# A change to a kernel

A Trainium2 kernel in Tile for eight cores. Each change is traced through the code before it is run; then its result is given, and at the end why.

## The inputs

From the reference program:

~~~python
D_MODEL = 2048
BATCH = 1
SEQ = 256
DEPTH = 2
N_A_LAYERS = DEPTH // 2
N_B_LAYERS = DEPTH - N_A_LAYERS
GDN_HEADS = 16
GDN_DK = 128
GDN_DV = 128
GDN_QK_WIDTH = GDN_HEADS * GDN_DK
GDN_V_WIDTH = GDN_HEADS * GDN_DV
GDN_CONV_CH = 2 * GDN_QK_WIDTH + GDN_V_WIDTH
GDN_PROJ = GDN_CONV_CH + GDN_V_WIDTH + 2 * GDN_HEADS
CONV_WIDTH = 4
CHUNK = 64
GDN_EPS = 1e-6
DIFF_HEADS = 16
DIFF_DK = D_MODEL // DIFF_HEADS // 2
DIFF_DV = 2 * DIFF_DK
DIFF_Q_WIDTH = 2 * DIFF_HEADS * DIFF_DK
DIFF_V_WIDTH = DIFF_HEADS * DIFF_DV
Q_BLOCK = 128
SUBLN_EPS = 1e-5
D_FF = 4 * D_MODEL
ALPHA = (2 * DEPTH) ** 0.25
BETA = (8 * DEPTH) ** -0.25
LN_EPS = 1e-5
kernel_name = "yoco_gdn_diffattn_hybrid"
_drawn_inputs = setup_float32
def setup_float32(seed: int = 0) -> dict:
    key = jax.random.key(0)
    ks = jax.random.split(key, 16)
    nrm = lambda k, shape, scale: jax.random.normal(k, shape, jnp.float32) * scale
    x = nrm(ks[0], (BATCH, SEQ, D_MODEL), 1.0)
    gdn_w_in = nrm(ks[1], (N_A_LAYERS, D_MODEL, GDN_PROJ), D_MODEL ** -0.5)
    gdn_conv_w = nrm(ks[2], (N_A_LAYERS, CONV_WIDTH, GDN_CONV_CH), CONV_WIDTH ** -0.5)
    gdn_a_log = jnp.log(jax.random.uniform(ks[3], (N_A_LAYERS, GDN_HEADS), jnp.float32, 1.0, 16.0))
    dt = jnp.exp(jax.random.uniform(ks[4], (N_A_LAYERS, GDN_HEADS), jnp.float32, math.log(1e-3), math.log(1e-1)))
    gdn_dt_bias = dt + jnp.log(-jnp.expm1(-dt))
    gdn_norm_w = 1.0 + nrm(ks[5], (N_A_LAYERS, GDN_DV), 0.02)
    gdn_w_out = nrm(ks[6], (N_A_LAYERS, GDN_V_WIDTH, D_MODEL), GDN_V_WIDTH ** -0.5 * BETA)
    diff_w_q = nrm(ks[7], (N_B_LAYERS, D_MODEL, DIFF_Q_WIDTH), D_MODEL ** -0.5)
    diff_lambda = nrm(ks[8], (N_B_LAYERS, 4, DIFF_DK), 0.1)
    diff_subln_w = 1.0 + nrm(ks[9], (N_B_LAYERS, DIFF_DV), 0.02)
    diff_w_o = nrm(ks[10], (N_B_LAYERS, DIFF_V_WIDTH, D_MODEL), DIFF_V_WIDTH ** -0.5 * BETA)
    shared_w_kv = nrm(ks[11], (D_MODEL, DIFF_Q_WIDTH + DIFF_V_WIDTH), D_MODEL ** -0.5)
    mlp_w_up = nrm(ks[12], (DEPTH, D_MODEL, D_FF), D_MODEL ** -0.5)
    mlp_w_down = nrm(ks[13], (DEPTH, D_FF, D_MODEL), D_FF ** -0.5 * BETA)
    ln_g = 1.0 + nrm(ks[14], (DEPTH, 2, D_MODEL), 0.02)
    ln_b = nrm(ks[15], (DEPTH, 2, D_MODEL), 0.02)
    return {"x": x, "gdn_w_in": gdn_w_in, "gdn_conv_w": gdn_conv_w, "gdn_a_log": gdn_a_log,
            "gdn_dt_bias": gdn_dt_bias, "gdn_norm_w": gdn_norm_w, "gdn_w_out": gdn_w_out,
            "diff_w_q": diff_w_q, "diff_lambda": diff_lambda, "diff_subln_w": diff_subln_w,
            "diff_w_o": diff_w_o, "shared_w_kv": shared_w_kv, "mlp_w_up": mlp_w_up,
            "mlp_w_down": mlp_w_down, "ln_g": ln_g, "ln_b": ln_b}
def setup_float32(seed=0):
    import zlib
    import numpy as np
    out = dict(_drawn_inputs(seed))
    spreads = {}
    factors = {'gdn_norm_w': 8.0, 'diff_subln_w': 21.499}
    for name, (base, spread) in spreads.items():
        noise = np.random.default_rng([zlib.crc32(name.encode()), seed]).standard_normal(out[name].shape)
        drawn = base * np.exp(spread * noise) if base else spread * noise
        out[name] = __import__('jax').numpy.asarray(drawn.astype(out[name].dtype))
    for name, factor in factors.items():
        out[name] = (out[name] * factor).astype(out[name].dtype)
    return out
def setup_inputs():
    return {k: jnp.asarray(v).astype(jnp.bfloat16) for k, v in setup_float32(0).items()}
~~~

## The kernel

This version passes the check below.

~~~python
import math
import ml_dtypes
import numpy as np
import concourse.bass as bass
from concourse import mybir
BF = mybir.dt.bfloat16
F32 = mybir.dt.float32
ACT = mybir.ActivationFunctionType
ALU = mybir.AluOpType
AX = mybir.AxisListType
P = 128
KT = 16
ALPHA = 4.0 ** 0.25
LN_EPS = 1e-5
GDN_EPS = 1e-6
SUBLN_EPS = 1e-5
LAMBDA_INIT = 0.8 - 0.6 * math.exp(-0.3)
ALL = ("core_a", "core_b", "hbm")
GROUPS = [list(range(8))]
def input_shard_spec():
    return {
        "gdn_w_out": (None, None, ALL),
        "diff_w_q": (None, None, ALL),
        "diff_w_o": (None, None, ALL),
        "mlp_w_up": (None, None, ALL),
        "mlp_w_down": (None, ALL, None),
        "ln_g": (None, None, ALL),
        "ln_b": (None, None, ALL),
        "gdn_a_log": (None, ALL),
        "gdn_dt_bias": (None, ALL),
    }
def _constants():
    i = np.arange(P)
    lv = np.zeros((P, 7, P), np.float32)
    for n in range(7):
        b = 1 << n
        jj, ii = i[:, None], i[None, :]
        lv[:, n, :] = (jj // (2 * b) == ii // (2 * b)) & (ii % (2 * b) >= b) & (jj % (2 * b) < b)
    triu = (i[:, None] <= i[None, :]).astype(np.float32)
    ident = np.eye(P, dtype=np.float32)
    neg = np.where(i[None, :] <= i[:, None], 0.0, -1e30).astype(np.float32)
    bf = np.concatenate([lv.reshape(P, 7 * P), triu, ident, neg], axis=1).astype(ml_dtypes.bfloat16)
    f32 = np.concatenate([triu, ident], axis=1).astype(np.float32)
    return bf, f32
def kernel(tc, ins, outs):
    nc = tc.nc
    out = outs[0]
    cbf_np, cf_np = _constants()
    cbf_d = nc.inline_tensor(cbf_np, name="cbf_table")
    cf_d = nc.inline_tensor(cf_np, name="cf_table")
    pid = nc.sync.partition_id()
    from contextlib import ExitStack
    ET = mybir.EngineType
    SYNC = mybir.DependencyInfo(mybir.DependencyClass.Sync, mybir.DependencyReason.DATA)
    with ExitStack() as st:
        const = st.enter_context(tc.sbuf_pool(name="const", bufs=1))
        wpool = st.enter_context(tc.sbuf_pool(name="w", bufs=11))
        recv = st.enter_context(tc.sbuf_pool(name="recv", bufs=1))
        pmm = st.enter_context(tc.psum_pool(name="pmm", bufs=4))
        psm = st.enter_context(tc.psum_pool(name="psm", bufs=4))
        gst = st.enter_context(ExitStack())
        gp = gst.enter_context(tc.sbuf_pool(name="gdn", bufs=1))
        def mm_tile(dt=F32, cols=512):
            return pmm.tile([P, cols], dt, name="mm")
        def sm_tile(dt=F32, cols=512):
            return psm.tile([P, cols], dt, name="sm")
        hist = []
        def load(eng, o, i, keep=8):
            ins_ = eng.dma_start(out=o, in_=i)
            if keep and len(hist) >= keep:
                tc.add_manual_dep(ins_.ins, hist[-keep].ins.name, SYNC, reason="bounded prefetch")
            hist.append(ins_)
        cbf = const.tile([P, 10 * P], BF, name="cbf")
        identt = const.tile([P, P], BF, name="identt")
        nc.scalar.dma_start(out=identt[:], in_=cbf_d[:, 8 * P:9 * P])
        ident = identt[:]
        xinb = wpool.tile([P, 4096], BF, name="w")
        xin = [xinb[:, h * 2048:(h + 1) * 2048] for h in range(2)]
        for h in range(2):
            for q in range(2):
                load(nc.sync, xin[h][:, q * 1024:(q + 1) * 1024], ins["x"][0, h * P:(h + 1) * P, q * 1024:(q + 1) * 1024])
        w_in = ins["gdn_w_in"][0]
        wab = const.tile([P, KT, 4], BF, name="wab")
        pidv = nc.scalar.partition_id()
        for j in range(2):
            nc.scalar.dma_start(
                out=wab[:, :, 2 * j:2 * j + 2],
                in_=w_in[:, bass.ds(pidv * 2 + (8192 + 16 * j), 2)].rearrange("(k p) c -> p k c", p=P))
        cwn = const.tile([4, 3, 256], BF, name="cwn")
        nc.scalar.dma_start(
            out=cwn[:],
            in_=ins["gdn_conv_w"][0].rearrange("j (s c) -> j s c", s=3)[:, :, bass.ds(pidv * 256, 256)])
        cf = const.tile([P, 2 * P], F32, name="cf")
        nc.gpsimd.dma_start(out=cf[:], in_=cf_d[:, :])
        alog = const.tile([P, 2], BF, name="alog")
        dtb = const.tile([P, 2], BF, name="dtb")
        nc.gpsimd.dma_start(out=alog[:], in_=ins["gdn_a_log"][0, :].partition_broadcast(P))
        nc.gpsimd.dma_start(out=dtb[:], in_=ins["gdn_dt_bias"][0, :].partition_broadcast(P))
        nc.gpsimd.dma_start(out=cbf[:], in_=cbf_d[:, :])
        nw = const.tile([P, P], BF, name="nw")
        sw = const.tile([P, P], BF, name="sw")
        nc.gpsimd.dma_start(out=nw[:], in_=ins["gdn_norm_w"][0, :].partition_broadcast(P))
        nc.gpsimd.dma_start(out=sw[:], in_=ins["diff_subln_w"][0, :].partition_broadcast(P))
        lp = const.tile([P, 4, 64], BF, name="lp")
        nc.gpsimd.dma_start(
            out=lp[:].rearrange("p a b -> p (a b)"),
            in_=ins["diff_lambda"][0].rearrange("a b -> (a b)").partition_broadcast(P))
        lnn = const.tile([8, 256], BF, name="lnn")
        nc.gpsimd.dma_start(out=lnn[0:4, :], in_=ins["ln_g"].rearrange("l s c -> (l s) c"))
        nc.gpsimd.dma_start(out=lnn[4:8, :], in_=ins["ln_b"].rearrange("l s c -> (l s) c"))
        lvmask = cbf[:, 0:7 * P].rearrange("p (l c) -> p l c", l=7)
        triu_b = cbf[:, 7 * P:8 * P]
        negm = cbf[:, 9 * P:10 * P]
        triu_f = cf[:, 0:P]
        ident_f = cf[:, P:2 * P]
        ones_f = const.tile([P, P], F32, name="ones_f")
        nc.vector.memset(ones_f[:], 1.0)
        onesD = const.tile([P, 1], BF, name="onesD")
        nc.vector.memset(onesD[:], 1.0 / 2048.0)
        nhalf = const.tile([P, 4], F32, name="nhalf")
        nc.vector.memset(nhalf[:], -0.5)
        epst = const.tile([P, 2], F32, name="epst")
        nc.vector.memset(epst[:, 0:1], 0.0)
        nc.vector.memset(epst[:, 1:2], LN_EPS / 8.0)
        def load_cols(src, c0, dyn, chunks=4, kt=KT, keep=4):
            t = wpool.tile([P, 4096], BF, name="w")
            v = t[:].rearrange("p (k c) -> p k c", k=kt)
            ncol = 4096 // kt
            s = src[:, bass.ds(pid * ncol + c0, ncol)] if dyn else src[:, c0:c0 + ncol]
            s = s.rearrange("(k p) c -> p k c", p=P)
            step = kt // chunks
            for i in range(chunks):
                load(nc.sync, v[:, i * step:(i + 1) * step, :], s[:, i * step:(i + 1) * step, :], keep)
            return v
        w_k, w_q, w_v, w_z = [load_cols(w_in, 2048 * s, True, keep=8) for s in (1, 0, 2, 3)]
        xown_in = const.tile([P, 2, 256], BF, name="xown_in")
        nc.sync.dma_start(
            out=xown_in[:], in_=ins["x"][0, :, bass.ds(pid * 256, 256)].rearrange("(h p) c -> p h c", p=P))
        w_out = load_cols(ins["gdn_w_out"][0], 0, False)
        up = [[load_cols(ins["mlp_w_up"][0], 256 * c, False) for c in range(4)], None]
        dn = [[load_cols(ins["mlp_w_down"][0], 512 * c, False, kt=8) for c in range(4)], None]
        wkv_k = load_cols(ins["shared_w_kv"], 0, True)
        wq = load_cols(ins["diff_w_q"][0], 0, False)
        wkv_v = load_cols(ins["shared_w_kv"], 2048, True)
        wo = load_cols(ins["diff_w_o"][0], 0, False)
        up[1] = [load_cols(ins["mlp_w_up"][1], 256 * c, False) for c in range(4)]
        dn[1] = [load_cols(ins["mlp_w_down"][1], 512 * c, False, kt=8) for c in range(4)]
        names = ["o", "s1", "x1", "a1", "s2", "x2", "o2", "s3", "x3", "a2", "s4", "fin"]
        alias = {"o2": "o", "x3": "x1", "a2": "a1", "fin": "x2"}
        rb = {}
        for h in range(2):
            for n in names:
                if n in alias:
                    rb[n, h] = rb[alias[n], h]
                    continue
                shp, dt = ([P, 8, 2], F32) if n[0] == "s" else ([P, 8, 256], BF)
                rb[n, h] = recv.tile(shp, dt, name=f"r_{n}{h}")
        cc = st.enter_context(tc.collective(
            replica_groups=GROUPS, shared_outs=[rb[n, h][:] for h in range(2) for n in names if n not in alias],
            sems=len(rb)))
        sem = {key: cc.sems[i] for i, key in enumerate(rb)}
        st.enter_context(tc.manual_schedule(engines={ET.PE, ET.DVE, ET.Activation, ET.Pool}))
        def send(key, src):
            cc.remote_dma_broadcast_einops(rb[key][:], src, remote_sem=sem[key], repeat="R p f -> S p R f")
        def send_a2a(key, src):
            cc.remote_dma_broadcast_einops(rb[key][:], src, remote_sem=sem[key], rearrange="R p S f -> S p R f")
        def recvd(key):
            cc.wait_inc(sem[key], 16, acquire=[rb[key][:]])
            return rb[key]
        ea = const.tile([P, 2], F32, name="ea")
        nc.scalar.activation(ea[:], alog[:], ACT.Exp)
        xT = gp.tile([P, KT, 256], BF, name="xT")
        n = 0
        for h in range(2):
            for g in range(4):
                ps = mm_tile(BF, 1024)
                for q in range(4):
                    k = 4 * g + q
                    nc.tensor.transpose(ps[:, q * P:(q + 1) * P], xin[h][:, k * P:(k + 1) * P], ident)
                cp = nc.vector.tensor_copy if n % 2 else nc.scalar.copy
                cp(xT[:, 4 * g:4 * g + 4, h * P:(h + 1) * P], ps[:, 0:512].rearrange("p (q c) -> p q c", q=4))
                n += 1
        ps = sm_tile(BF, 1024)
        for s in range(3):
            for t in range(2):
                i = 2 * s + t
                nc.tensor.transpose(ps[:, 4 * i:4 * i + 4], cwn[:, s, t * P:(t + 1) * P], ident[0:4, 0:4])
        cw = const.tile([P, 6, 4], F32, name="cw")
        nc.vector.tensor_copy(cw[:].rearrange("p a b -> p (a b)"), ps[:, 0:24])
        diag = gp.tile([P, 6, 4, P], BF, name="diag")
        def make_diag(s):
            for t in range(2):
                for j in range(4):
                    nc.vector.tensor_scalar(diag[:, 2 * s + t, j, :], ident, cw[:, 2 * s + t, j:j + 1], None, op0=ALU.mult)
        make_diag(1)
        gps = sm_tile()
        for h in range(2):
            for k in range(KT):
                nc.tensor.matmul(gps[:, 4 * h:4 * h + 4], xT[:, k, h * P:(h + 1) * P], wab[:, k, :],
                                 start=(k == 0), stop=(k == KT - 1))
        abt = gp.tile([P, 2, 4], F32, name="abt")
        gv = gps[:, 0:8].rearrange("p (h c) -> p h c", h=2)
        nc.vector.tensor_copy(abt[:, :, 0:2], gv[:, :, 0:2])
        nc.vector.tensor_tensor(abt[:, :, 2:4], gv[:, :, 2:4], dtb[:].unsqueeze(1).to_broadcast([P, 2, 2]), op=ALU.add)
        av = abt[:, :, 2:4]
        g4 = [P, 2, 2]
        na = gp.tile(g4, F32, name="na")
        nc.vector.scalar_tensor_tensor(na[:], av, -1.0, av, op0=ALU.mult, op1=ALU.min)
        e_ = gp.tile(g4, F32, name="e_")
        nc.scalar.activation(e_[:], na[:], ACT.Exp)
        l_ = gp.tile(g4, F32, name="l_")
        nc.scalar.activation(l_[:], e_[:], ACT.Ln, bias=1.0)
        spl = gp.tile(g4, F32, name="spl")
        nc.vector.scalar_tensor_tensor(spl[:], av, 0.0, l_[:], op0=ALU.max, op1=ALU.add)
        g = gp.tile([P, 4], F32, name="g")
        nc.vector.scalar_tensor_tensor(g[:].rearrange("p (h c) -> p h c", h=2), spl[:], -1.0,
                                       ea[:].unsqueeze(1).to_broadcast(g4), op0=ALU.mult, op1=ALU.mult)
        tb = gp.tile(g4, F32, name="tb")
        nc.scalar.activation(tb[:], abt[:, :, 0:2], ACT.Tanh, scale=0.5)
        beta = gp.tile([P, 4], F32, name="beta")
        nc.vector.tensor_scalar(beta[:], tb[:].rearrange("p h c -> p (h c)"), 1.0, 0.5, op0=ALU.add, op1=ALU.mult)
        hb = gp.tile([P, 4], F32, name="hb")
        nc.vector.tensor_scalar(hb[:], beta[:], 0.5, None, op0=ALU.mult)
        gq = sm_tile()
        nc.tensor.matmul(gq[:, 0:4], triu_f, g[:], start=True, stop=True)
        nc.tensor.matmul(gq[:, 4:8], ones_f[:], g[:], start=True, stop=True)
        G = gp.tile([P, 8], F32, name="G")
        nc.vector.tensor_copy(G[:], gq[:, 0:8])
        gl = gp.tile([P, 4], F32, name="gl")
        nc.vector.tensor_tensor(gl[:], G[:, 4:8], G[:, 0:4], op=ALU.subtract)
        eg = gp.tile([P, 8], F32, name="eg")
        nc.scalar.activation(eg[:, 0:4], G[:, 0:4], ACT.Exp)
        nc.scalar.activation(eg[:, 4:8], gl[:], ACT.Exp)
        grow = gp.tile([P, 4, P], F32, name="grow")
        nc.vector.tensor_copy(grow[:], g[:].unsqueeze(2).to_broadcast([P, 4, P]))
        gr = sm_tile()
        for u in range(4):
            nc.tensor.matmul(gr[:, u * P:(u + 1) * P], grow[:, u, :], triu_f, start=True, stop=True)
        dec = gp.tile([P, 4, P], F32, name="dec")
        for u in range(4):
            nc.scalar.activation(dec[:, u, :], gr[:, u * P:(u + 1) * P], ACT.Relu, scale=-1.0, bias=G[:, u:u + 1])
        nc.scalar.activation(grow[:], dec[:], ACT.Exp, scale=-1.0)
        mdec = gp.tile([P, 4, P], BF, name="mdec")
        nc.gpsimd.tensor_tensor(mdec[:], grow[:], triu_b.unsqueeze(1).to_broadcast([P, 4, P]), op=ALU.mult)
        pbuf = gp.tile([P, 6, 259], BF, name="pbuf")
        nc.vector.memset(pbuf[:, :, 0:3], 0.0)
        def proj(s, w):
            ps = mm_tile()
            for t in range(2):
                for k in range(KT):
                    nc.tensor.matmul(ps[:, t * 256:(t + 1) * 256], w[:, k, t * P:(t + 1) * P], xT[:, k, :],
                                     start=(k == 0), stop=(k == KT - 1))
                cp = nc.vector.tensor_copy if t else nc.scalar.copy
                cp(pbuf[:, 2 * s + t, 3:259], ps[:, t * 256:(t + 1) * 256])
        sl = {}
        def conv(s):
            ps = mm_tile()
            for h in range(2):
                for hd in range(2):
                    u = 2 * h + hd
                    for j in range(4):
                        nc.tensor.matmul(ps[:, u * P:(u + 1) * P], pbuf[:, 2 * s + hd, h * P + j:h * P + j + P],
                                         diag[:, 2 * s + hd, j, :], start=(j == 0), stop=(j == 3))
            th = gp.tile([P, 512], F32, name="th")
            nc.scalar.activation(th[:], ps[:], ACT.Tanh, scale=0.5)
            t = gp.tile([P, 4, P], BF, name=f"sl{s}")
            nc.vector.scalar_tensor_tensor(t[:].rearrange("p u c -> p (u c)"), th[:], 1.0, ps[:], op0=ALU.add, op1=ALU.mult)
            sl[s] = t
        def sumsq(s, scale, eps, nm):
            ss = gp.tile([P, 4], F32, name="ss" + nm)
            junk = gp.tile([P, 4, P], BF, name="junk")
            for u in range(4):
                if u % 2:
                    nc.vector.scalar_tensor_tensor(junk[:, u, :], sl[s][:, u, :], scale, sl[s][:, u, :],
                                                   op0=ALU.mult, op1=ALU.mult, accum_out=ss[:, u:u + 1])
                else:
                    nc.scalar.activation(junk[:, u, :], sl[s][:, u, :], ACT.Square, scale=scale ** 0.5, accum_out=ss[:, u:u + 1])
            nc.vector.tensor_scalar(ss[:], ss[:], eps, None, op0=ALU.add)
            r = gp.tile([P, 4], F32, name="r" + nm)
            nc.gpsimd.tensor_tensor(r[:], ss[:], nhalf[:], op=ALU.pow)
            return r
        proj(1, w_k)
        conv(1)
        make_diag(0)
        rk = sumsq(1, 1.0, 4 * GDN_EPS, "k")
        rkb = gp.tile([P, 4], F32, name="rkb")
        nc.vector.tensor_tensor(rkb[:], rk[:], beta[:], op=ALU.mult)
        rkx = gp.tile([P, 4], F32, name="rkx")
        kn = gp.tile([P, 4, 2, P], BF, name="kn")
        for u in range(4):
            nc.vector.tensor_scalar(kn[:, u, 0, :], sl[1][:, u, :], rk[:, u:u + 1], None, op0=ALU.mult)
            nc.vector.tensor_scalar(kn[:, u, 1, :], sl[1][:, u, :], rkb[:, u:u + 1], None, op0=ALU.mult)
        nc.vector.tensor_tensor(rkx[:, 0:2], rk[:, 0:2], eg[:, 4:6], op=ALU.mult)
        nc.vector.tensor_tensor(rkx[:, 2:4], rkb[:, 2:4], eg[:, 2:4], op=ALU.mult)
        proj(0, w_q)
        kT = gp.tile([P, 4, 2, P], BF, name="kT")
        tp = sm_tile(BF, 1024)
        for u in range(4):
            for i in range(2):
                nc.tensor.transpose(tp[:, (2 * u + i) * P:(2 * u + i + 1) * P], kn[:, u, i, :], ident)
        kTf = kT[:].rearrange("p u i c -> p (u i c)")
        nc.scalar.copy(kTf[:, 0:512], tp[:, 0:512])
        nc.vector.tensor_copy(kTf[:, 512:1024], tp[:, 512:1024])
        ua = sm_tile()
        for u in range(4):
            nc.tensor.matmul(ua[:, u * P:(u + 1) * P], kT[:, u, 0, :], kT[:, u, 1, :], start=True, stop=True)
        U = gp.tile([P, 4, P], BF, name="U")
        nc.vector.tensor_tensor(U[:].rearrange("p u c -> p (u c)"), ua[:], mdec[:].rearrange("p u c -> p (u c)"), op=ALU.mult)
        Ul = gp.tile([P, 7, 4, P], BF, name="Ul")
        for n in range(7):
            eng = nc.vector if n < 4 else nc.gpsimd
            eng.tensor_tensor(Ul[:, n], U[:], lvmask[:, n, :].unsqueeze(1).to_broadcast([P, 4, P]), op=ALU.mult)
            if n == 0:
                E0 = gp.tile([P, 4, P], BF, name="E0")
                nc.vector.tensor_tensor(E0[:], ident.unsqueeze(1).to_broadcast([P, 4, P]), Ul[:, 0], op=ALU.subtract)
        dps = sm_tile(BF, 1024)
        for u in range(4):
            nc.tensor.transpose(dps[:, u * P:(u + 1) * P], E0[:, u, :], ident)
        D0 = gp.tile([P, 4, P], BF, name="D0")
        nc.scalar.copy(D0[:].rearrange("p u c -> p (u c)"), dps[:, 0:512])
        E = {h: E0[:, 2 * h:2 * h + 2, :] for h in range(2)}
        D = {h: D0[:, 2 * h:2 * h + 2, :] for h in range(2)}
        def flat(ap):
            return ap.rearrange("p u c -> p (u c)")
        def inv_level(n):
            Pm = {}
            for h in range(2):
                pp = sm_tile()
                for d in range(2):
                    nc.tensor.matmul(pp[:, d * P:(d + 1) * P], Ul[:, n, 2 * h + d, :], D[h][:, d, :], start=True, stop=True)
                Pm[h] = gp.tile([P, 2, P], BF, name=f"Pm{h}")
                nc.scalar.copy(flat(Pm[h][:]), pp[:, 0:256])
            for h in range(2):
                de = sm_tile()
                for d in range(2):
                    nc.tensor.matmul(de[:, 256 + d * P:256 + (d + 1) * P], Pm[h][:, d, :], E[h][:, d, :], start=True, stop=True)
                if n < 6:
                    for d in range(2):
                        nc.tensor.matmul(de[:, d * P:(d + 1) * P], E[h][:, d, :], Pm[h][:, d, :], start=True, stop=True)
                E2 = gp.tile([P, 2, P], BF, name=f"E{h}_{n % 2}")
                if n < 6:
                    D2 = gp.tile([P, 2, P], BF, name=f"D{h}_{n % 2}")
                    nc.vector.tensor_tensor(flat(D2[:]), flat(D[h]), de[:, 0:256], op=ALU.subtract)
                    D[h] = D2[:]
                nc.vector.tensor_tensor(flat(E2[:]), flat(E[h]), de[:, 256:512], op=ALU.subtract)
                E[h] = E2[:]
        conv(0)
        inv_level(1)
        rq = sumsq(0, float(P), P * 4 * GDN_EPS, "q")
        proj(2, w_v)
        inv_level(2)
        qn = gp.tile([P, 6, P], BF, name="qn")
        rqe = gp.tile([P, 2], F32, name="rqe")
        nc.vector.tensor_tensor(rqe[:], rq[:, 2:4], eg[:, 2:4], op=ALU.mult)
        for u in range(4):
            nc.vector.tensor_scalar(qn[:, u, :], sl[0][:, u, :], rq[:, u:u + 1], None, op0=ALU.mult)
        for d in range(2):
            nc.vector.tensor_scalar(qn[:, 4 + d, :], sl[0][:, 2 + d, :], rqe[:, d:d + 1], None, op0=ALU.mult)
        make_diag(2)
        inv_level(3)
        tp = sm_tile(BF, 1024)
        for i in range(6):
            nc.tensor.transpose(tp[:, i * P:(i + 1) * P], qn[:, i, :], ident)
        qT = gp.tile([P, 6, P], BF, name="qT")
        nc.scalar.copy(flat(qT[:]), tp[:, 0:768])
        conv(2)
        inv_level(4)
        vb = gp.tile([P, 4, P], BF, name="vb")
        kx = gp.tile([P, 4, P], BF, name="kx")
        for u in range(4):
            nc.vector.tensor_scalar(vb[:, u, :], sl[2][:, u, :], hb[:, u:u + 1], None, op0=ALU.mult)
            nc.vector.tensor_scalar(kx[:, u, :], sl[1][:, u, :], rkx[:, u:u + 1], None, op0=ALU.mult)
        at_ = sm_tile()
        for u in range(4):
            nc.tensor.matmul(at_[:, u * P:(u + 1) * P], kT[:, u, 0, :], qT[:, u, :], start=True, stop=True)
        AT = gp.tile([P, 4, P], BF, name="AT")
        nc.vector.tensor_tensor(flat(AT[:]), at_[:], flat(mdec[:]), op=ALU.mult)
        inv_level(5)
        nwh = const.tile([P, P], BF, name="nwh")
        nc.gpsimd.tensor_scalar(nwh[:], nw[:], 0.5, None, op0=ALU.mult)
        zw = {}
        for h in range(2):
            zps = mm_tile()
            for k in range(KT):
                nc.tensor.matmul(zps[:, 0:256], xT[:, k, h * P:(h + 1) * P], w_z[:, k, :], start=(k == 0), stop=(k == KT - 1))
            zt = gp.tile([P, 256], F32, name=f"zt{h}")
            nc.scalar.activation(zt[:], zps[:, 0:256], ACT.Tanh, scale=0.5)
            nc.vector.scalar_tensor_tensor(zt[:], zt[:], 1.0, zps[:, 0:256], op0=ALU.add, op1=ALU.mult)
            zw[h] = gp.tile([P, 2, P], BF, name=f"zw{h}")
            nc.gpsimd.tensor_tensor(zw[h][:], zt[:].rearrange("p (h c) -> p h c", h=2),
                                    nwh[:].unsqueeze(1).to_broadcast([P, 2, P]), op=ALU.mult)
            if h == 0:
                inv_level(6)
        lpm = const.tile([P, 2, 64], F32, name="lpm")
        nc.gpsimd.tensor_tensor(lpm[:], lp[:, 0::2, :], lp[:, 1::2, :], op=ALU.mult)
        swl = const.tile([P, P], BF, name="swl")
        nc.gpsimd.tensor_scalar(swl[:], sw[:], 1.0 - LAMBDA_INIT, None, op0=ALU.mult)
        def rms_scale(pool, o_ps, zwt, eps, payload):
            junk = pool.tile([P, P], BF, name="rjunk")
            ss = pool.tile([P, 2], F32, name="rss")
            for hd in range(2):
                nc.scalar.activation(junk[:], o_ps[:, hd * P:(hd + 1) * P], ACT.Square,
                                     scale=P ** -0.5, accum_out=ss[:, hd:hd + 1])
            nc.vector.tensor_scalar(ss[:], ss[:], eps, None, op0=ALU.add)
            r = pool.tile([P, 2], F32, name="rrr")
            nc.gpsimd.tensor_tensor(r[:], ss[:], nhalf[:, 0:2], op=ALU.pow)
            og = pool.tile([P, 2, P], BF, name="rog")
            pt = sm_tile(BF, 1024)
            for hd in range(2):
                nc.vector.scalar_tensor_tensor(og[:, hd, :], o_ps[:, hd * P:(hd + 1) * P], r[:, hd:hd + 1],
                                               zwt[:, hd, :], op0=ALU.mult, op1=ALU.mult)
                nc.tensor.transpose(pt[:, hd * P:(hd + 1) * P], og[:, hd, :], ident)
            nc.vector.tensor_copy(payload, pt[:, 0:256])
        vnA, vnB = sm_tile(), mm_tile()
        for d in range(2):
            nc.tensor.matmul(vnA[:, d * P:(d + 1) * P], E[0][:, d, :], vb[:, d, :], start=True, stop=True)
        wp = mm_tile()
        for d in range(2):
            nc.tensor.matmul(wp[:, d * P:(d + 1) * P], kx[:, 2 + d, :], E[1][:, d, :], start=True, stop=True)
        vnew = gp.tile([P, 4, P], BF, name="vnew")
        nc.vector.tensor_copy(flat(vnew[:, 0:2, :]), vnA[:, 0:256])
        nwT = gp.tile([P, 2, P], BF, name="nwT")
        nc.scalar.activation(flat(nwT[:]), wp[:, 0:256], ACT.Copy, scale=-1.0)
        sps = mm_tile()
        for d in range(2):
            nc.tensor.matmul(sps[:, d * P:(d + 1) * P], kx[:, d, :], vnew[:, d, :], start=True, stop=True)
        oA = sm_tile()
        for d in range(2):
            nc.tensor.matmul(oA[:, d * P:(d + 1) * P], AT[:, d, :], vnew[:, d, :], start=True, stop=True)
        S = gp.tile([P, 2, P], BF, name="S")
        nc.scalar.copy(flat(S[:]), sps[:, 0:256])
        payA = gp.tile([P, 256], BF, name="payA")
        for d in range(2):
            nc.tensor.matmul(vnB[:, d * P:(d + 1) * P], E[1][:, d, :], vb[:, 2 + d, :], start=True, stop=False)
            nc.tensor.matmul(vnB[:, d * P:(d + 1) * P], nwT[:, d, :], S[:, d, :], start=False, stop=True)
        nc.vector.tensor_copy(flat(vnew[:, 2:4, :]), vnB[:, 0:256])
        rms_scale(gp, oA, zw[0], GDN_EPS, payA[:])
        send(("o", 0), payA[:])
        oB = mm_tile()
        for d in range(2):
            dst = oB[:, d * P:(d + 1) * P]
            nc.tensor.matmul(dst, AT[:, 2 + d, :], vnew[:, 2 + d, :], start=True, stop=False)
            nc.tensor.matmul(dst, qT[:, 4 + d, :], S[:, d, :], start=False, stop=True)
        payB = gp.tile([P, 256], BF, name="payB")
        rms_scale(gp, oB, zw[1], GDN_EPS, payB[:])
        send(("o", 1), payB[:])
        xo = const.tile([P, 2, 256], BF, name="xo")
        ps = sm_tile(BF, 1024)
        for h in range(2):
            for t in range(2):
                nc.tensor.transpose(ps[:, (2 * h + t) * P:(2 * h + t + 1) * P], xown_in[:, h, t * P:(t + 1) * P], ident)
        nc.vector.tensor_copy(xo[:].rearrange("p h c -> p (h c)"), ps[:, 0:512])
        ps = sm_tile(BF, 1024)
        for t in range(2):
            nc.tensor.transpose(ps[:, 8 * t:8 * t + 8], lnn[:, t * P:(t + 1) * P], ident[0:8, 0:8])
        lnp = const.tile([P, 2, 8], F32, name="lnp")
        nc.vector.tensor_copy(lnp[:].rearrange("p a b -> p (a b)"), ps[:, 0:16])
        lps = const.tile([P, 2], F32, name="lps")
        nc.vector.tensor_reduce(lps[:], lpm[:], axis=AX.X, op=ALU.add)
        lpe = const.tile([P, 2], F32, name="lpe")
        nc.scalar.activation(lpe[:], lps[:], ACT.Exp)
        neglam = const.tile([P, 1], F32, name="neglam")
        nc.vector.tensor_tensor(neglam[:], lpe[:, 1:2], lpe[:, 0:1], op=ALU.subtract)
        nc.vector.tensor_scalar(neglam[:], neglam[:], -LAMBDA_INIT, None, op0=ALU.add)
        gst.close()
        sb = st.enter_context(tc.sbuf_pool(name="sb", bufs=2))
        def ln(h, skey, xkey, l, s, psrc, res, name, keep):
            y = sb.tile([P, 256], BF, name="y")
            nc.vector.scalar_tensor_tensor(y[:], res, ALPHA, psrc, op0=ALU.mult, op1=ALU.add)
            y2 = sb.tile([P, 256], BF, name="y2")
            nc.scalar.activation(y2[:], y[:], ACT.Square)
            sp = sm_tile()
            for c, src in enumerate((y, y2)):
                for t in range(2):
                    nc.tensor.matmul(sp[:, c:c + 1], src[:, t * P:(t + 1) * P], onesD[:], start=(t == 0), stop=(t == 1))
            stt = sb.tile([P, 2], F32, name="stt")
            nc.vector.tensor_tensor(stt[:], sp[:, 0:2], epst[:], op=ALU.add)
            send((skey, h), stt[:])
            yield
            sall = recvd((skey, h))
            mv = sb.tile([P, 2], F32, name="mv")
            nc.vector.tensor_reduce(mv[:], sall[:].rearrange("p r s -> p s r"), axis=AX.X, op=ALU.add)
            nm = sb.tile([P, 1], F32, name="nm")
            nc.vector.tensor_scalar(nm[:], mv[:, 0:1], -1.0, None, op0=ALU.mult)
            var = sb.tile([P, 1], F32, name="var")
            nc.vector.scalar_tensor_tensor(var[:], mv[:, 0:1], nm[:], mv[:, 1:2], op0=ALU.mult, op1=ALU.add)
            rn = sb.tile([P, 2, P], F32, name="rn")
            r1 = sb.tile([P, 2], F32, name="r1")
            nc.gpsimd.tensor_tensor(r1[:, 0:1], var[:], nhalf[:, 0:1], op=ALU.pow)
            nc.vector.tensor_tensor(r1[:, 1:2], r1[:, 0:1], nm[:], op=ALU.mult)
            nc.vector.tensor_copy(rn[:], r1[:].unsqueeze(2).to_broadcast([P, 2, P]))
            yield
            bp = sm_tile()
            for c in range(2):
                nc.tensor.matmul(bp[:, c * P:(c + 1) * P], rn[:, c, :], ident_f, start=True, stop=True)
            t1 = sb.tile([P, 2, P], F32, name="t1")
            nc.vector.tensor_tensor(t1[:], y[:].rearrange("p (t c) -> p t c", t=2),
                                    bp[:, 0:P].unsqueeze(1).to_broadcast([P, 2, P]), op=ALU.mult)
            t2 = sb.tile([P, 2, P], F32, name="t2")
            nc.vector.tensor_tensor(t2[:], t1[:], bp[:, P:2 * P].unsqueeze(1).to_broadcast([P, 2, P]), op=ALU.add)
            xo_ = sb.tile([P, 256], BF, name=name)
            j = 2 * l + s
            for t in range(2):
                nc.vector.tensor_scalar(xo_[:, t * P:(t + 1) * P], t2[:, t, :], lnp[:, t, j:j + 1], lnp[:, t, 4 + j:5 + j],
                                        op0=ALU.mult, op1=ALU.add)
            keep[h] = xo_
            if xkey:
                send((xkey, h), xo_[:])
                yield
            else:
                tp = sm_tile(BF, 1024)
                for t in range(2):
                    nc.tensor.transpose(tp[:, t * P:(t + 1) * P], xo_[:, t * P:(t + 1) * P], ident)
                fp = sb.tile([P, 256], BF, name="fpay")
                nc.vector.tensor_copy(fp[:], tp[:, 0:256])
                send(("fin", h), fp[:])
                f = recvd(("fin", h))
                nc.sync.dma_start(out=out[0, h * P:(h + 1) * P, :].rearrange("p (r c) -> p r c", r=8), in_=f[:])
        def out_proj(h, w, okey):
            o = recvd((okey, h))
            ps = mm_tile()
            for t in range(2):
                for k in range(KT):
                    nc.tensor.matmul(ps[:, t * P:(t + 1) * P], w[:, k, t * P:(t + 1) * P],
                                     o[:, k // 2, (k % 2) * P:(k % 2 + 1) * P], start=(k == 0), stop=(k == KT - 1))
            return ps
        def mlp(h, l, xkey, akey):
            xa = recvd((xkey, h))
            hT = sb.tile([P, 8, P], BF, name="hT")
            for g in range(2):
                ps = mm_tile()
                for f in range(4):
                    ft = 4 * g + f
                    for k in range(KT):
                        nc.tensor.matmul(ps[:, f * P:(f + 1) * P], up[l][ft // 2][:, k, (ft % 2) * P:(ft % 2 + 1) * P],
                                         xa[:, k // 2, (k % 2) * P:(k % 2 + 1) * P], start=(k == 0), stop=(k == KT - 1))
                    if f % 2:
                        r = sb.tile([P, 256], F32, name="relu")
                        c0 = (f - 1) * P
                        nc.scalar.activation(r[:], ps[:, c0:c0 + 256], ACT.Relu)
                        nc.vector.tensor_tensor(hT[:, ft - 1:ft + 1, :].rearrange("p f c -> p (f c)"), r[:], r[:], op=ALU.mult)
                        yield
            pay = sb.tile([P, 8, 256], BF, name="apay")
            for c in range(4):
                ps = mm_tile()
                for f in range(4):
                    for k in range(8):
                        nc.tensor.matmul(ps[:, f * P:(f + 1) * P], dn[l][c][:, k, f * P:(f + 1) * P], hT[:, k, :],
                                         start=(k == 0), stop=(k == 7))
                nc.scalar.copy(pay[:, 2 * c, :], ps[:, 0:256])
                nc.vector.tensor_copy(pay[:, 2 * c + 1, :], ps[:, 256:512])
                if c == 3:
                    send_a2a((akey, h), pay[:])
                yield
        def fold(h, akey):
            a = recvd((akey, h))
            ps = sm_tile()
            for r in range(8):
                nc.tensor.matmul(ps[:, 0:256], ident, a[:, r, :], start=(r == 0), stop=(r == 7))
            return ps
        kTs = const.tile([P, 2, 256], BF, name="kTs")
        vs = const.tile([P, 2, 256], BF, name="vs")
        qz = {}
        for h in range(2):
            qz[h] = const.tile([P, 2, 2, P], BF, name=f"qz{h}")
            nc.gpsimd.memset(qz[h][:], 0.0)
        def attn(h):
            xa = recvd(("x2", h))
            def rhs(k):
                return xa[:, k // 2, (k % 2) * P:(k % 2 + 1) * P]
            def proj_T(w):
                ps = mm_tile()
                for t in range(2):
                    for k in range(KT):
                        nc.tensor.matmul(ps[:, t * P:(t + 1) * P], w[:, k, t * P:(t + 1) * P], rhs(k),
                                         start=(k == 0), stop=(k == KT - 1))
                return ps
            ps = proj_T(wkv_k)
            nc.scalar.copy(kTs[:, :, h * P:(h + 1) * P], ps[:, 0:256].rearrange("p (t c) -> p t c", t=2))
            yield
            ps = proj_T(wq)
            v = ps[:, 0:256].rearrange("p (t c) -> p t c", t=2)
            nc.vector.tensor_copy(qz[h][0:64, :, 0, :], v[0:64])
            nc.vector.tensor_copy(qz[h][64:128, :, 1, :], v[64:128])
            yield
            nk = (h + 1) * P
            pm = sb.tile([P, 2, 2, 256], BF, name="pm")
            mx = sb.tile([P, 4], F32, name="mx")
            sm = sb.tile([P, 4], F32, name="sms")
            nb = sb.tile([P, 4], F32, name="nb")
            psv = mm_tile()
            def v_mm(lo, hi):
                for k in range(lo, hi):
                    nc.tensor.matmul(psv[:, 0:256], rhs(k), wkv_v[:, k, :], start=(k == 0), stop=(k == KT - 1))
            v_mm(0, 4)
            for hd in range(2):
                ps = sm_tile()
                for c in range(2):
                    d = ps[:, c * 256:c * 256 + nk]
                    nc.tensor.matmul(d, qz[h][:, hd, c, :], kTs[:, hd, 0:nk], start=True, stop=False)
                    nc.tensor.matmul(ps[:, c * 256 + nk - P:c * 256 + nk], ident, negm, start=False, stop=True)
                nc.vector.tensor_reduce(mx[:, 2 * hd:2 * hd + 2], ps[:].rearrange("p (c k) -> p c k", c=2)[:, :, 0:nk],
                                        axis=AX.X, op=ALU.max)
                nc.vector.tensor_scalar(nb[:, 2 * hd:2 * hd + 2], mx[:, 2 * hd:2 * hd + 2], -0.125, None, op0=ALU.mult)
                for c in range(2):
                    i = 2 * hd + c
                    nc.scalar.activation(pm[:, hd, c, 0:nk], ps[:, c * 256:c * 256 + nk], ACT.Exp, scale=0.125,
                                         bias=nb[:, i:i + 1], accum_out=sm[:, i:i + 1])
            v_mm(4, KT)
            nc.scalar.copy(vs[:, h, :], psv[:, 0:256])
            ri = sb.tile([P, 2, 2], F32, name="ri")
            nc.vector.reciprocal(ri[:].rearrange("p a b -> p (a b)"), sm[:])
            nc.vector.tensor_scalar(ri[:, :, 1], ri[:, :, 1], neglam[:], None, op0=ALU.mult)
            at = sb.tile([P, 2, 256], BF, name="at")
            t1 = sb.tile([P, 2, 256], BF, name="at1")
            yield
            tp = sm_tile(BF, 1024)
            for hd in range(2):
                nc.vector.tensor_scalar(t1[:, hd, 0:nk], pm[:, hd, 1, 0:nk], ri[:, hd, 1:2], None, op0=ALU.mult)
                nc.vector.scalar_tensor_tensor(at[:, hd, 0:nk], pm[:, hd, 0, 0:nk], ri[:, hd, 0:1], t1[:, hd, 0:nk],
                                               op0=ALU.mult, op1=ALU.add)
                for b in range(h + 1):
                    nc.tensor.transpose(tp[:, (2 * hd + b) * P:(2 * hd + b + 1) * P], at[:, hd, b * P:(b + 1) * P], ident)
            aT = sb.tile([P, 2, 2, P], BF, name="aT")
            tv = tp[:, 0:512].rearrange("p (h b c) -> p h b c", h=2, b=2)
            nc.vector.tensor_copy(aT[:, :, 0:h + 1, :], tv[:, :, 0:h + 1, :])
            yield
            o_ps = sm_tile()
            for hd in range(2):
                for b in range(h + 1):
                    nc.tensor.matmul(o_ps[:, hd * P:(hd + 1) * P], aT[:, hd, b, :], vs[:, b, hd * P:(hd + 1) * P],
                                     start=(b == 0), stop=(b == h))
            pay = sb.tile([P, 256], BF, name="pay")
            rms_scale(sb, o_ps, swl[:].unsqueeze(1).to_broadcast([P, 2, P]), SUBLN_EPS, pay[:])
            send(("o2", h), pay[:])
            yield
        x1, x2, x3, x4 = {}, {}, {}, {}
        def chain(h):
            ps = out_proj(h, w_out, "o")
            yield from ln(h, "s1", "x1", 0, 0, ps[:, 0:256], xo[:, h, :], "x1own", x1)
            yield from mlp(h, 0, "x1", "a1")
            ps = fold(h, "a1")
            yield from ln(h, "s2", "x2", 0, 1, ps[:, 0:256], x1[h][:], "x2own", x2)
            yield from attn(h)
            ps = out_proj(h, wo, "o2")
            yield from ln(h, "s3", "x3", 1, 0, ps[:, 0:256], x2[h][:], "x3own", x3)
            yield from mlp(h, 1, "x3", "a2")
            ps = fold(h, "a2")
            yield from ln(h, "s4", None, 1, 1, ps[:, 0:256], x3[h][:], "x4own", x4)
        ch = [chain(0), chain(1)]
        order = (
            "a b a a b b aaaaaaaa"
            "bbbb a b a a bbb a a"
            " b a b b a b a a"
            "")
        for c in order.replace(" ", ""):
            for _ in ch["ab".index(c)]:
                break
        for c in ch:
            for _ in c:
                pass
~~~

## The check

Each version is built for the chip and then run in the instruction-level simulator with its race detector on. The run must end, and the outputs must be finite and agree with the reference within bounds. A version can fail by a data race, a semaphore race, a deadlock, NaN or inf, wrong values, a read of memory that it has not written, or a refusal by the build. The simulator fills memory that was never written with NaN and refuses most reads of bytes that still belong to an earlier tile. Tile gives a tile its slot at its first write; tiles of one tag take their slots in the order in which the code first writes them, while other ready work may be reordered; a deadlock over slots is found when the kernel is built.

## Change 1, to the kernel above

~~~diff
--- before.py
+++ after.py
@@ -80,12 +80,7 @@
             for q in range(2):
                 load(nc.sync, xin[h][:, q * 1024:(q + 1) * 1024], ins["x"][0, h * P:(h + 1) * P, q * 1024:(q + 1) * 1024])
         w_in = ins["gdn_w_in"][0]
-        wab = const.tile([P, KT, 4], BF, name="wab")
         pidv = nc.scalar.partition_id()
-        for j in range(2):
-            nc.scalar.dma_start(
-                out=wab[:, :, 2 * j:2 * j + 2],
-                in_=w_in[:, bass.ds(pidv * 2 + (8192 + 16 * j), 2)].rearrange("(k p) c -> p k c", p=P))
         cwn = const.tile([4, 3, 256], BF, name="cwn")
         nc.scalar.dma_start(
             out=cwn[:],
@@ -132,7 +127,10 @@
             for i in range(chunks):
                 load(nc.sync, v[:, i * step:(i + 1) * step, :], s[:, i * step:(i + 1) * step, :], keep)
             return v
-        w_k, w_q, w_v, w_z = [load_cols(w_in, 2048 * s, True, keep=8) for s in (1, 0, 2, 3)]
+        w_k = load_cols(w_in, 2048, True, keep=8)
+        wabn = const.tile([P, KT, 32], BF, name="wabn")
+        nc.sync.dma_start(out=wabn[:], in_=w_in[:, 8192:8224].rearrange("(k p) c -> p k c", p=P))
+        w_q, w_v, w_z = [load_cols(w_in, 2048 * s, True, keep=8) for s in (0, 2, 3)]
         xown_in = const.tile([P, 2, 256], BF, name="xown_in")
         nc.sync.dma_start(
             out=xown_in[:], in_=ins["x"][0, :, bass.ds(pid * 256, 256)].rearrange("(h p) c -> p h c", p=P))
@@ -167,8 +165,8 @@
         def recvd(key):
             cc.wait_inc(sem[key], 16, acquire=[rb[key][:]])
             return rb[key]
-        ea = const.tile([P, 2], F32, name="ea")
-        nc.scalar.activation(ea[:], alog[:], ACT.Exp)
+        warm = const.tile([P, 1], F32, name="warm")
+        nc.scalar.activation(warm[:], ones_f[:, 0:1], ACT.Ln)
         xT = gp.tile([P, KT, 256], BF, name="xT")
         n = 0
         for h in range(2):
@@ -193,55 +191,6 @@
                 for j in range(4):
                     nc.vector.tensor_scalar(diag[:, 2 * s + t, j, :], ident, cw[:, 2 * s + t, j:j + 1], None, op0=ALU.mult)
         make_diag(1)
-        gps = sm_tile()
-        for h in range(2):
-            for k in range(KT):
-                nc.tensor.matmul(gps[:, 4 * h:4 * h + 4], xT[:, k, h * P:(h + 1) * P], wab[:, k, :],
-                                 start=(k == 0), stop=(k == KT - 1))
-        abt = gp.tile([P, 2, 4], F32, name="abt")
-        gv = gps[:, 0:8].rearrange("p (h c) -> p h c", h=2)
-        nc.vector.tensor_copy(abt[:, :, 0:2], gv[:, :, 0:2])
-        nc.vector.tensor_tensor(abt[:, :, 2:4], gv[:, :, 2:4], dtb[:].unsqueeze(1).to_broadcast([P, 2, 2]), op=ALU.add)
-        av = abt[:, :, 2:4]
-        g4 = [P, 2, 2]
-        na = gp.tile(g4, F32, name="na")
-        nc.vector.scalar_tensor_tensor(na[:], av, -1.0, av, op0=ALU.mult, op1=ALU.min)
-        e_ = gp.tile(g4, F32, name="e_")
-        nc.scalar.activation(e_[:], na[:], ACT.Exp)
-        l_ = gp.tile(g4, F32, name="l_")
-        nc.scalar.activation(l_[:], e_[:], ACT.Ln, bias=1.0)
-        spl = gp.tile(g4, F32, name="spl")
-        nc.vector.scalar_tensor_tensor(spl[:], av, 0.0, l_[:], op0=ALU.max, op1=ALU.add)
-        g = gp.tile([P, 4], F32, name="g")
-        nc.vector.scalar_tensor_tensor(g[:].rearrange("p (h c) -> p h c", h=2), spl[:], -1.0,
-                                       ea[:].unsqueeze(1).to_broadcast(g4), op0=ALU.mult, op1=ALU.mult)
-        tb = gp.tile(g4, F32, name="tb")
-        nc.scalar.activation(tb[:], abt[:, :, 0:2], ACT.Tanh, scale=0.5)
-        beta = gp.tile([P, 4], F32, name="beta")
-        nc.vector.tensor_scalar(beta[:], tb[:].rearrange("p h c -> p (h c)"), 1.0, 0.5, op0=ALU.add, op1=ALU.mult)
-        hb = gp.tile([P, 4], F32, name="hb")
-        nc.vector.tensor_scalar(hb[:], beta[:], 0.5, None, op0=ALU.mult)
-        gq = sm_tile()
-        nc.tensor.matmul(gq[:, 0:4], triu_f, g[:], start=True, stop=True)
-        nc.tensor.matmul(gq[:, 4:8], ones_f[:], g[:], start=True, stop=True)
-        G = gp.tile([P, 8], F32, name="G")
-        nc.vector.tensor_copy(G[:], gq[:, 0:8])
-        gl = gp.tile([P, 4], F32, name="gl")
-        nc.vector.tensor_tensor(gl[:], G[:, 4:8], G[:, 0:4], op=ALU.subtract)
-        eg = gp.tile([P, 8], F32, name="eg")
-        nc.scalar.activation(eg[:, 0:4], G[:, 0:4], ACT.Exp)
-        nc.scalar.activation(eg[:, 4:8], gl[:], ACT.Exp)
-        grow = gp.tile([P, 4, P], F32, name="grow")
-        nc.vector.tensor_copy(grow[:], g[:].unsqueeze(2).to_broadcast([P, 4, P]))
-        gr = sm_tile()
-        for u in range(4):
-            nc.tensor.matmul(gr[:, u * P:(u + 1) * P], grow[:, u, :], triu_f, start=True, stop=True)
-        dec = gp.tile([P, 4, P], F32, name="dec")
-        for u in range(4):
-            nc.scalar.activation(dec[:, u, :], gr[:, u * P:(u + 1) * P], ACT.Relu, scale=-1.0, bias=G[:, u:u + 1])
-        nc.scalar.activation(grow[:], dec[:], ACT.Exp, scale=-1.0)
-        mdec = gp.tile([P, 4, P], BF, name="mdec")
-        nc.gpsimd.tensor_tensor(mdec[:], grow[:], triu_b.unsqueeze(1).to_broadcast([P, 4, P]), op=ALU.mult)
         pbuf = gp.tile([P, 6, 259], BF, name="pbuf")
         nc.vector.memset(pbuf[:, :, 0:3], 0.0)
         def proj(s, w):
@@ -275,13 +224,58 @@
                                                    op0=ALU.mult, op1=ALU.mult, accum_out=ss[:, u:u + 1])
                 else:
                     nc.scalar.activation(junk[:, u, :], sl[s][:, u, :], ACT.Square, scale=scale ** 0.5, accum_out=ss[:, u:u + 1])
-            nc.vector.tensor_scalar(ss[:], ss[:], eps, None, op0=ALU.add)
             r = gp.tile([P, 4], F32, name="r" + nm)
-            nc.gpsimd.tensor_tensor(r[:], ss[:], nhalf[:], op=ALU.pow)
+            nc.gpsimd.tensor_scalar(r[:], ss[:], eps, -0.5, op0=ALU.add, op1=ALU.pow)
             return r
         proj(1, w_k)
+        ea = const.tile([P, 2], F32, name="ea")
+        nc.scalar.activation(ea[:], alog[:], ACT.Exp)
+        gps = sm_tile()
+        for h in range(2):
+            for k in range(KT):
+                nc.tensor.matmul(gps[:, 32 * h:32 * h + 32], xT[:, k, h * P:(h + 1) * P], wabn[:, k, :],
+                                 start=(k == 0), stop=(k == KT - 1))
+        abt = gp.tile([P, 2, 4], F32, name="abt")
+        gs = gp.tile([P, 64], F32, name="gs")
+        nc.vector.tensor_copy(gs[:], gps[:, 0:64])
+        pidd = nc.vector.partition_id()
+        gv = gs[:].rearrange("p (h c) -> p h c", h=2)
+        nc.vector.tensor_copy(abt[:, :, 0:2], gv[:, :, bass.ds(pidd * 2, 2)])
+        nc.vector.tensor_tensor(abt[:, :, 2:4], gv[:, :, bass.ds(pidd * 2 + 16, 2)],
+                                dtb[:].unsqueeze(1).to_broadcast([P, 2, 2]), op=ALU.add)
+        av = abt[:, :, 2:4]
+        g4 = [P, 2, 2]
+        na = gp.tile(g4, F32, name="na")
+        nc.vector.scalar_tensor_tensor(na[:], av, -1.0, av, op0=ALU.mult, op1=ALU.min)
+        e_ = gp.tile(g4, F32, name="e_")
+        nc.scalar.activation(e_[:], na[:], ACT.Exp)
+        l_ = gp.tile(g4, F32, name="l_")
+        nc.scalar.activation(l_[:], e_[:], ACT.Ln, bias=1.0)
+        spl = gp.tile(g4, F32, name="spl")
+        nc.vector.scalar_tensor_tensor(spl[:], av, 0.0, l_[:], op0=ALU.max, op1=ALU.add)
+        g = gp.tile([P, 4], F32, name="g")
+        nc.vector.scalar_tensor_tensor(g[:].rearrange("p (h c) -> p h c", h=2), spl[:], -1.0,
+                                       ea[:].unsqueeze(1).to_broadcast(g4), op0=ALU.mult, op1=ALU.mult)
+        tb = gp.tile(g4, F32, name="tb")
+        nc.scalar.activation(tb[:], abt[:, :, 0:2], ACT.Tanh, scale=0.5)
+        beta = gp.tile([P, 4], F32, name="beta")
+        nc.vector.tensor_scalar(beta[:], tb[:].rearrange("p h c -> p (h c)"), 1.0, 0.5, op0=ALU.add, op1=ALU.mult)
+        hb = gp.tile([P, 4], F32, name="hb")
+        nc.vector.tensor_scalar(hb[:], beta[:], 0.5, None, op0=ALU.mult)
+        make_diag(0)
         conv(1)
-        make_diag(0)
+        gq = sm_tile()
+        nc.tensor.matmul(gq[:, 0:4], triu_f, g[:], start=True, stop=True)
+        nc.tensor.matmul(gq[:, 4:8], ones_f[:], g[:], start=True, stop=True)
+        G = gp.tile([P, 8], F32, name="G")
+        nc.vector.tensor_copy(G[:], gq[:, 0:8])
+        gl = gp.tile([P, 4], F32, name="gl")
+        nc.vector.tensor_tensor(gl[:], G[:, 4:8], G[:, 0:4], op=ALU.subtract)
+        eg = gp.tile([P, 8], F32, name="eg")
+        nc.scalar.activation(eg[:, 0:4], G[:, 0:4], ACT.Exp)
+        nc.scalar.activation(eg[:, 4:8], gl[:], ACT.Exp)
+        grow = gp.tile([P, 4, P], F32, name="grow")
+        nc.vector.tensor_copy(grow[:], g[:].unsqueeze(2).to_broadcast([P, 4, P]))
         rk = sumsq(1, 1.0, 4 * GDN_EPS, "k")
         rkb = gp.tile([P, 4], F32, name="rkb")
         nc.vector.tensor_tensor(rkb[:], rk[:], beta[:], op=ALU.mult)
@@ -301,6 +295,15 @@
         kTf = kT[:].rearrange("p u i c -> p (u i c)")
         nc.scalar.copy(kTf[:, 0:512], tp[:, 0:512])
         nc.vector.tensor_copy(kTf[:, 512:1024], tp[:, 512:1024])
+        gr = sm_tile()
+        for u in range(4):
+            nc.tensor.matmul(gr[:, u * P:(u + 1) * P], grow[:, u, :], triu_f, start=True, stop=True)
+        dec = gp.tile([P, 4, P], F32, name="dec")
+        for u in range(4):
+            nc.scalar.activation(dec[:, u, :], gr[:, u * P:(u + 1) * P], ACT.Relu, scale=-1.0, bias=G[:, u:u + 1])
+        nc.scalar.activation(grow[:], dec[:], ACT.Exp, scale=-1.0)
+        mdec = gp.tile([P, 4, P], BF, name="mdec")
+        nc.gpsimd.tensor_tensor(mdec[:], grow[:], triu_b.unsqueeze(1).to_broadcast([P, 4, P]), op=ALU.mult)
         ua = sm_tile()
         for u in range(4):
             nc.tensor.matmul(ua[:, u * P:(u + 1) * P], kT[:, u, 0, :], kT[:, u, 1, :], start=True, stop=True)
@@ -401,9 +404,8 @@
             for hd in range(2):
                 nc.scalar.activation(junk[:], o_ps[:, hd * P:(hd + 1) * P], ACT.Square,
                                      scale=P ** -0.5, accum_out=ss[:, hd:hd + 1])
-            nc.vector.tensor_scalar(ss[:], ss[:], eps, None, op0=ALU.add)
             r = pool.tile([P, 2], F32, name="rrr")
-            nc.gpsimd.tensor_tensor(r[:], ss[:], nhalf[:, 0:2], op=ALU.pow)
+            nc.gpsimd.tensor_scalar(r[:], ss[:], eps, -0.5, op0=ALU.add, op1=ALU.pow)
             og = pool.tile([P, 2, P], BF, name="rog")
             pt = sm_tile(BF, 1024)
             for hd in range(2):
@@ -650,9 +652,10 @@
         ch = [chain(0), chain(1)]
         order = (
             "a b a a b b aaaaaaaa"
-            "bbbb a b a a bbb a a"
-            " b a b b a b a a"
-            "")
+            "bb a bb aa bb aaa b a b a"
+            "b a bb aa bbb aa b a b aaa b a bb a"
+            "bb a bb aa"
+            )
         for c in order.replace(" ", ""):
             for _ in ch["ab".index(c)]:
                 break
~~~

### Trace

1. Hunks in order.
 - `wab` and its two scalar-queue DMAs go; `pidv` stays for `cwn`.
 - `wabn` [P,16,32] bf16 in `const`, loaded on `nc.sync` after `w_k`; `w_q, w_v, w_z` follow.
 - `ea` moves; `warm` [P,1] gets Ln of `ones_f[:, 0:1]`.
 - The gate block moves behind `proj(1, w_k)`. `gps` is now 64 columns wide, copied to a new `gs` [P,64] F32, then sliced at `pidd`.
 - `sumsq` and `rms_scale` fuse add-eps and pow into one `nc.gpsimd.tensor_scalar`.
 - `make_diag(0)` goes before `conv(1)`. `gq`, `G`, `eg`, `grow` come after `conv(1)`; `gr`, `dec`, `mdec` after `kT`.
 - `order` is rewritten.

2. Does `w_in[:, 8192:8224]` stay in bounds and hold the same columns? GDN_PROJ = 6144 + 2048 + 32 = 8224, so the slice ends exactly at the edge. The old code read 8192 + 2·pid and 8208 + 2·pid. In a 32-column block these are columns 2·pid and 16 + 2·pid, which is what `bass.ds(pidd * 2, 2)` and `bass.ds(pidd * 2 + 16, 2)` take. For pid 0: 0..1 and 16..17; pid 3: 6..7 and 22..23; pid 7: 14..15 and 30..31. The last stays inside 32.

3. The `wabn` DMA has 128 × 16 = 2048 runs of 64 B, 128 per engine at 16 engines. The Trainium skill's DMA page puts the limit at 65,535 descriptors per engine. Both sides have shape [128,16,32] and bf16, so no cast is asked of a hardware-generated DMA. It is not appended to `hist`, so the `hist[-keep]` edges between loads are unchanged. `wabn` is in a bufs=1 pool with its own name, so it waits for no slot.

4. `gps`: for h=0 the 16 matmuls write columns 0:32, for h=1 columns 32:64. `lhsT` is [128,128] and `rhs` is `wabn[:, k, :]`, [128,32]. The h=1 start clears bank bits while group h=0 is already complete. The PSUM page says only bits are cleared, not data, so columns 0:32 keep their sums. `nc.vector.tensor_copy(gs[:], gps[:, 0:64])` reads exactly the 64 written columns.

5. Are the register-offset reads legal? They are VectorE reads of SBUF (`gs`), fp32, so every start is a multiple of 4 bytes. Shapes: `abt[:, :, 0:2]` is [P,2,2] and `gv[:, :, ds]` is [P,2,2]. The add has two SBUF inputs, `gs` and `dtb`, both starting at partition 0, so the different-quadrant hang does not arise. The register belongs to the engine that uses it: `pidd = nc.vector.partition_id()`. The printed lines do not show how that call lowers inside `manual_schedule`; `pid` and `pidv` are created before it. No printed line forbids it there. With its range 0..7 the bound holds; the removed `wab` slice already closed exactly on 8224 with that range.

6. `warm`: `ones_f` is written by a VectorE memset earlier in the code, and ln(1) = 0. Nothing reads `warm`. `ea` is computed before `g` reads it, from `alog`, loaded much earlier.

7. Does any moved name get read before its write? In the new order: `proj(1)` needs `xT`, `pbuf` and `w_k`, all before it. `beta`, `hb` and `g` come before `conv(1)`; `rkb` reads `beta` later. `conv(1)` needs `diag` slices 2,3 from `make_diag(1)`, still earlier. `make_diag(0)` writes slices 0,1, which `conv(0)` reads much later. `G` and `eg` precede `rkx`, which reads `eg[:, 4:6]` and `eg[:, 2:4]`. `grow` is written before `gr`, overwritten by Exp only after `gr` matmuls and `dec`, then read by `mdec`. `mdec` precedes `U` and `AT`. All close.

8. In-order engines: could the new order make a cycle? PE: `proj(1)`, `gps`, `conv(1)`, `gq`, `proj(0)`, transposes, `gr`, `ua`. Each needs only work printed earlier on other engines. PSUM: `gps`, `gq`, `tp`, `gr`, `ua`, `dps` in `sm` are each drained by copies, activations or, for `ua`, the multiply into `U`, printed before the fourth later tile. No `sm` tile among them stays live across four others. In this stretch `mm` holds only `proj` and `conv` tiles, drained at once.

9. `nc.gpsimd.tensor_scalar(r[:], ss[:], eps, -0.5, op0=ALU.add, op1=ALU.pow)`: value (ss + eps)^-0.5, identical to the old pair. Operands are SBUF, fp32; no PSUM is touched by Pool. `ss` columns come from ACT and DVE accumulators, or ACT alone in `rms_scale`. All four (or two) columns are written first. Pool already evaluated `pow` between tensors, and tensor_scalar with immediates appears as `nwh`. Sums of squares are nonnegative with a positive eps, so no NaN arises. Whether Pool takes pow with an immediate, the Trainium skill does not say; nothing printed contradicts it.

10. Space: `wabn` adds 896 B net, `gs` 256 B, `warm` a few. Rough total: w 88 KiB, recv 32.5, const about 16, gdn about 61, near 198 KiB of about 208. The margin exceeds 5 KiB.

11. `order` steps. Per chain: 1 `out_proj` and s1 send, 2, 3 x1 send, 4–7 up, 8–11 down, 12 fold and s2, 13, 14 x2 send, 15–19 attn, 20 wo and s3, 21, 22 x3 send, 23–26 up1, 27–30 down1, 31, 32, 33 end. First row: a=11, b=3. Second row: b5 a12 b7 a14 b9 a17 b10 a18 b11 a19. Third: b12 a20 b14 a22 b17 a24 b18 a25 b19 a28 b20 a29 b22 a30. Fourth: b24 a31 b26 a33. Then b finishes from 27. `break` leaves the generator alive, held by `ch`.

12. Do the 11 `w` slots deadlock? Load n needs n−11 earlier tiles released by both chains. `wkv_v` (17) needs `w_out`: b1, done. `wo` (18) at a20 needs `up[0][0]`: b4, while b=12. `up[1][0..2]` at a23–a25 need `up[0][1..3]`: b5–b7. `up[1][3]` at a26 needs `dn[0][0]`: b8. `dn[1][0..2]` at a27–a29 need `dn[0][1..3]`: b9–b11. `dn[1][3]` at a30 needs `wkv_k`: b15, and b is at 22. Every need is printed earlier.

13. Other slots: each chain holds at most one `y`, `hT`, `apay` or `pm`, and `sb` has two. The `mm` tile kept across `yield` in `mlp` is one per chain; between a25 and a26 only b19 runs. With four slots this closes.

14. Receives and shared buffers: each `recvd` follows its own core's send, in the same chain or, for `o`, before the chains, and all cores run one order. All 24 keys have separate semaphores (`sems=len(rb)`). The aliases are per h: x3 lands in x1 after s3 is received from all, and s3 follows each core's x1 reads. Likewise a2 after the a1 fold, and fin after attn's x2 reads. The new interleave does not reorder one chain.

15. Attention across chains: `kTs` half 0 is written at a15 and `vs` half 0 at a17; b17 and b19 read them later. a17 reads only columns 0:128, and b15 writes 128:256 afterwards. Ordered.

16. Weighing: no fault found. The riskiest new access is the register-offset read of `gs`, closed by `gv[:, :, bass.ds(pidd * 2 + 16, 2)]` ending at 32 for pid 7 on a fully written SBUF tile. Residual doubt is builder acceptance of `partition_id` on VectorE and Pool pow with an immediate. Forecast: it passes.

Verdict before the run: it passes the check (chance of passing: 84 in 100).

### Result

The version was refused by the build.

~~~text
AssertionError: tensor_scalar on nc.gpsimd: op0=add and op1=pow must each be one of bypass, add, subtract, mult, max, min, is_equal, is_gt, is_ge, is_le, is_lt, the Pool engine's TENSOR_SCALAR op set (neuron-cc: NCC_IXCG966 "Instruction engine check failed (Pool)"; a bit-vector op pair is a Vector-engine-only form there, NCC_IBIR766). not_equal and the bit-vector ops run on nc.vector.tensor_scalar; divide, pow, mod and abs_max on neither engine's tensor_scalar
~~~

## Trying a fix

The message refuses `tensor_scalar` on `nc.gpsimd` with `op0=add` and `op1=pow`: `pow` is outside Pool's listed set, and it is in neither engine's `tensor_scalar`. Step 9 held this only as a doubt. The fused line `nc.gpsimd.tensor_scalar(r[:], ss[:], eps, -0.5, op0=ALU.add, op1=ALU.pow)` stands in `sumsq`, where the build likely stopped first at `rk`, and the same line in `rms_scale` has the same slip. Moving it to `nc.vector` cannot help. A repair can take the power as the elementwise `tensor_tensor` against `nhalf`, which `ln` still uses, after eps has been added. The change took the VectorE add out of this path. Pool's set has `add`, and `nwh` shows its one-operation form, so the add stays on Pool, in place on `ss`.

~~~diff
--- before.py
+++ after.py
@@ -226,5 +226,6 @@
                     nc.scalar.activation(junk[:, u, :], sl[s][:, u, :], ACT.Square, scale=scale ** 0.5, accum_out=ss[:, u:u + 1])
             r = gp.tile([P, 4], F32, name="r" + nm)
-            nc.gpsimd.tensor_scalar(r[:], ss[:], eps, -0.5, op0=ALU.add, op1=ALU.pow)
+            nc.gpsimd.tensor_scalar(ss[:], ss[:], eps, None, op0=ALU.add)
+            nc.gpsimd.tensor_tensor(r[:], ss[:], nhalf[:], op=ALU.pow)
             return r
         proj(1, w_k)
@@ -406,5 +407,6 @@
                                      scale=P ** -0.5, accum_out=ss[:, hd:hd + 1])
             r = pool.tile([P, 2], F32, name="rrr")
-            nc.gpsimd.tensor_scalar(r[:], ss[:], eps, -0.5, op0=ALU.add, op1=ALU.pow)
+            nc.gpsimd.tensor_scalar(ss[:], ss[:], eps, None, op0=ALU.add)
+            nc.gpsimd.tensor_tensor(r[:], ss[:], nhalf[:, 0:2], op=ALU.pow)
             og = pool.tile([P, 2, P], BF, name="rog")
             pt = sm_tile(BF, 1024)
~~~

Both refused lines become an allowed Pool add and the `pow` form that passed before. Each partition is written and read by the same Pool core, Tile tracks `ss`, and no space is added. The values are again (ss + eps)^-0.5. What remains is what the refusal hid: `nc.vector.partition_id()` inside the manual schedule, the register-offset reads of `gs`, and the new `order`. The slot and range counts for these close, so a pass is likely. Chance of passing: 84 in 100.

The patched version passed the check.

The run confirms that the split in `sumsq` and `rms_scale` is accepted and that the values hold; it does not test either hunk alone, nor was the patched version run on a chip. The patch cures the fault. It gives up the single fused instruction, so Pool issues two, but VectorE's add stays out of the path. The remaining `pow`, in `ln`, already has the accepted form.

## Why change 1 failed

The rule comes from the build: each op of a `tensor_scalar` is checked against the list for that instruction form on its engine, not against everything that the engine can compute. Before the change VectorE's `tensor_scalar` did only the add, and the power went through Pool's `tensor_tensor` with the `nhalf` tile, so no scalar form ever carried it.

On a chip. The build refuses this version, so no program exists and nothing reaches a chip.

The trace in hindsight. Step 9 went wrong. It quoted the deciding line, checked memory, dtype and arithmetic, and then let it stand with "nothing printed contradicts it". It put together two separate facts: Pool runs pow in `tensor_tensor`, and Pool runs `tensor_scalar` with an immediate in `nwh`. The op set of an instruction form was assumed to be the op set of the engine.

The message prints the op list, and the code had already given a warning. Every pow in the first kernel is a `tensor_tensor` against `nhalf`, a tile made only to hold -0.5, and the only op in a Pool `tensor_scalar` there is mult. Step 16 named this as residual doubt yet ranked the `gs` read above it.

The doubt in step 5 closes: the patched version keeps `nc.vector.partition_id()` and the register-offset reads, and it passed. The counts in step 11 match the `order` string, which the patched version also keeps.

To carry over. For a `tensor_scalar`, fused or not, check each ALU op against that form's own list on the engine that runs it; by the message, `pow` is in neither engine's list. A pow that the engine takes in `tensor_tensor` with a constant tile is not thereby legal as an immediate op.
